# A change to a kernel

A Trainium2 kernel in Tile. Each change is traced through the code before it is run; then its result is given, and at the end why.

## The inputs

From the reference program:

~~~python
D_MODEL = 2048
BATCH = 1
SEQ = 256
DEPTH = 1
CHUNK = 64
QUERY_BLOCK = 128
SB_HEADS = 8
SB_HEAD_DIM = 128
MLA_HEADS = 8
MLA_NOPE_DIM = 128
MLA_ROPE_DIM = 64
MLA_V_DIM = 128
MLA_Q_RANK = 768
MLA_KV_RANK = 512
N_BRANCHES = 2
D_FF = -(-8 * D_MODEL // (3 * 256)) * 256
ROPE_THETA = 10000.0
NORM_EPS = 1e-6
NEG_INF = -1e30
SB_WIDTH = SB_HEADS * SB_HEAD_DIM
MLA_QK_DIM = MLA_NOPE_DIM + MLA_ROPE_DIM
IN_WIDTHS = [SB_WIDTH, SB_WIDTH, SB_WIDTH, MLA_Q_RANK, MLA_KV_RANK, MLA_ROPE_DIM, N_BRANCHES * D_MODEL]
D_IN = int(sum(IN_WIDTHS))
IN_OFFSETS = [int(o) for o in np.cumsum(IN_WIDTHS)[:-1]]
DA_HEADS = 4
DA_HD = 64
DA_W = DA_HEADS * 2 * DA_HD
SW_HEADS = 8
SW_KV = 2
SW_HD = 64
WINDOW = 128
SW_QW = SW_HEADS * SW_HD
SW_KW = SW_KV * SW_HD
MB_HEADS = 8
MB_HD = 64
MB_W = MB_HEADS * MB_HD
MB_BLOCK = 256
MB_TOPK = 3
MB_CHUNK = 32
Q_BLOCK = 128
N_BUCKETS = 32
MAX_DIST = 128
N_ATT_HEADS = DA_HEADS + SW_HEADS + MB_HEADS
N_BRANCH = 3
D_FF_2 = 5632
CONV_W = 3
def setup_inputs(seed=0):
    out = dict(first_inputs(seed))
    for name, value in second_inputs(seed + 1).items():
        if name != "x":
            out[name + "_2"] = value
    return out
def setup_inputs(seed=0):
    import zlib
    import numpy as np
    out = dict(_drawn_inputs(seed))
    spreads = {}
    factors = {'lam_q1_2': 153.881,
     'lam_k1_2': 2.769,
     'diff_subln_g_2': 18.718,
     'sinks_2': 44.238,
     'pre_mix_g_2': 3.103,
     'post_mix_g_2': 5.252,
     'pre_ffn_g_2': 4.31,
     'post_ffn_g_2': 68.028,
     'conv_b_2': 4.388,
     'lam_q2_2': 8.0,
     'lam_k2_2': 7.381}
    for name, (base, spread) in spreads.items():
        noise = np.random.default_rng([zlib.crc32(name.encode()), seed]).standard_normal(out[name].shape)
        drawn = base * np.exp(spread * noise) if base else spread * noise
        out[name] = __import__('jax').numpy.asarray(drawn.astype(out[name].dtype))
    for name, factor in factors.items():
        out[name] = (out[name] * factor).astype(out[name].dtype)
    return out
~~~

## The kernel

This version passes the check below. Parts that the changes do not touch are left out, as marked.

~~~python
import math
from contextlib import ExitStack
import numpy as np
import concourse.bass as bass
import concourse.bacc as bacc
import concourse.tile as tile
from concourse import mybir
from concourse.bass_utils import run_bass_kernel_spmd
F32 = mybir.dt.float32
F32R = mybir.dt.float32r
BF16 = mybir.dt.bfloat16
I32 = mybir.dt.int32
AF = mybir.ActivationFunctionType
OP = mybir.AluOpType
PSUM = bass.MemoryType.PSUM
P = 128
T = 256
NT = T // P
D = 2048
KD = D // P
FF = 5632
KF = FF // P
EPS = 1e-6
BIG = 1e30
LAM_INIT = 0.8 - 0.6 * math.exp(-0.3 * 0)
MAGIC = 1.5 * 2.0**23
def _two_pi():
    parts, rest = [], 2 * math.pi
    for i in range(4):
        step = 2.0 ** (-9 - 12 * i)
        c = math.floor(rest / step) * step
        parts.append(c)
        rest -= c
    return parts
TWO_PI = _two_pi()
G_BUFS = 64
PIECE = 1024
LOOK_DMA = 7
LOOK_SPLIT = 3
class Groups:
    def __init__(self):
        self.names, self.arrays, self.sizes = {}, {}, {}
    def add(self, key, w, col_groups, moving=()):
        flat, where, off = [], [], 0
        k = w.shape[0] // P
        w3 = w.reshape(k, P, w.shape[1])
        for i, cols in enumerate(col_groups):
            width = sum(b - a for a, b in cols)
            offs = []
            pk = PIECE // width
            for k0 in range(0, k, pk):
                kn = min(pk, k - k0)
                part = np.concatenate([w3[k0 : k0 + kn, :, a:b] for a, b in cols], axis=2)
                if i in moving:
                    part = np.concatenate([part[:, :, 0::2], part[:, :, 1::2]], axis=2)
                flat.append(np.ascontiguousarray(part.transpose(1, 0, 2)).reshape(-1))
                offs.append((off, k0, kn))
                off += P * kn * width
            where.append((width, offs))
        self.arrays["w_" + key] = np.concatenate(flat)
        self.sizes[key] = where
def heads(a, n, step, width, off=0):
    return [(a + i * step + off, a + i * step + off + width) for i in range(n)]
def span(a, n, w=512):
    return [[(a + i * w, a + (i + 1) * w)] for i in range(n)]
def column(v):
    return np.ascontiguousarray(v.reshape(-1, P).T)
def lay_out(x):
    g = Groups()
# ... lines 70 to 91 left out
        w2,
        span(0, 4, 256) + span(1024, 1) + swq + [[(2048, 2304)]]
        + span(2304, 4, 256) + span(3328, 1) + span(3840, 12),
        moving=(4, *range(12, 25)),
    )
    g.add("oa", x["w_oa_2"][0], span(0, 4), moving=range(4))
    perm = [h for i in range(4) for h in (i, 4 + i)]
    ob = x["w_ob_2"][0].reshape(8, 64, D)[perm].reshape(512, D)
    g.add("ob", ob, span(0, 4), moving=range(4))
    g.add("oc", x["w_oc_2"][0], span(0, 4), moving=range(4))
    g.add("out2", x["w_out_2"][0], span(0, 4), moving=range(4))
    g.add("up", x["w_up_2"][0], both)
    g.add("dn2", x["w_down_2"][0], span(0, 4), moving=range(4))
    a = g.arrays
    xx = x["x"][0]
    a["x_nat"] = np.ascontiguousarray(xx.reshape(NT, P, D).transpose(1, 0, 2))
    a["pos"] = np.ascontiguousarray(x["positions"][0].reshape(NT, P).T)
    cols, where = [], {}
    n = 0
    for name, v in [
        ("pre1", x["norm_pre_mix"][0]), ("qn", x["q_norm"][0]), ("kvn", x["kv_norm"][0]),
        ("ffn1", x["norm_pre_ffn"][0]), ("pre2", x["pre_mix_g_2"][0]), ("ffn2", x["pre_ffn_g_2"][0]),
        ("sub", x["diff_subln_g_2"][0]),
        ("cb", x["conv_b_2"][0]), ("cw0", x["conv_w_2"][0, 0]), ("cw1", x["conv_w_2"][0, 1]),
        ("cw2", x["conv_w_2"][0, 2]),
    ]:
        c = column(v)
        where[name] = n
        n += c.shape[1]
        cols.append(c)
    a["colv"] = np.ascontiguousarray(np.concatenate(cols, axis=1))
    a["bgates"] = np.ascontiguousarray(np.concatenate([x["b_gate"][0], x["b_gate_2"][0]])).reshape(1, -1)
    a["rows"] = np.ascontiguousarray(
        np.stack([x["norm_post_mix"][0], x["norm_post_ffn"][0], x["post_mix_g_2"][0], x["post_ffn_g_2"][0]])
    )
    a["lams"] = np.ascontiguousarray(
        np.concatenate([x["lam_q1_2"][0], x["lam_k1_2"][0], x["lam_q2_2"][0], x["lam_k2_2"][0], x["sinks_2"][0]])
    ).reshape(1, -1)
    tab = np.zeros((P, P), np.float32)
    tab[:32, :20] = x["rel_bias_table_2"]
# ... lines 132 to 134 left out
def consts(a):
# ... lines 136 to 141 left out
    mla = np.where((j[None, :] >= 192) & (i[:, None] < 64), np.float32(BIG), np.float32(0))
    a["c_mat"] = np.ascontiguousarray(np.concatenate([ident, low, neg1, strict, mla], axis=1).astype(np.float32))
    half = 32
    a["c_freq"] = np.tile(inv_freq(half)[None, :], (P, 1))
# ... lines 146 to 153 left out
def inv_freq(half):
    bits = FREQ_BITS
    assert len(bits) == half
    return np.array(bits, np.uint32).view(np.float32)
FREQ_BITS = [
# ... lines 159 to 163 left out
BUCKET_EDGES = [
# ... lines 165 to 167 left out
def rel_bucket(d):
    return np.searchsorted(np.array(BUCKET_EDGES), d, side="right") - 1
class Group:
    def __init__(self, key, idx, act, evac, kind="w", pre=None, hook=None, after=None):
        self.key, self.idx, self.act, self.evac = key, idx, act, evac
        self.kind, self.pre, self.hook, self.after = kind, pre, hook, after
        self.twin = self.of = self.ps = self.started = None
class Net:
    def __init__(self, ctx, tc, dram, sizes, colpos, out):
        self.tc, self.nc = tc, tc.nc
        self.dram, self.sizes, self.colpos, self.out = dram, sizes, colpos, out
        pool = lambda name, bufs, **k: ctx.enter_context(tc.tile_pool(name=name, bufs=bufs, **k))
        self.cpool = pool("c", 1)
        self.wpool = pool("w", 4)
        self.spool = pool("s", 24)
        self.mpool = pool("m", 4)
        self.gpool = pool("g", G_BUFS)
        self.pm = pool("pm", 4, space=PSUM)
        self.pa = pool("pa", 4, space=PSUM)
        self.n = 0
        self.queue, self.active, self.tail = [], [], []
        self.order, self.dma_at, self.split_at = [], 0, 0
        self.raws, self.wts = {}, {}
        self.mg = [None] * 4
    def name(self, s):
        self.n += 1
        return f"{s}_{self.n}"
    def g(self, s="g", dt=F32, shape=(P, 512)):
        return self.gpool.tile(list(shape), dt, tag="g", name=self.name(s))
    def pair(self, s):
        t = self.g(s, F32R)
        v = t.rearrange("p (t s b) -> p s t b", t=NT, s=2)
        return v[:, 0], v[:, 1], t
    def halves(self, s):
        t = self.g(s, F32R)
        return t[:, 0:T], t[:, T : 2 * T], t
    def aux(self, s="aux"):
        return self.pa.tile([P, 512], F32, tag="aux", name=self.name(s))
    def small(self, w=2, s="st"):
        t = self.spool.tile([P, 16], F32, tag="st", name=self.name(s))
        return t[:, 0:w]
    def const(self, shape, s, dt=F32):
        return self.cpool.tile(list(shape), dt, name=s)
    def col(self, name, i):
        c = self.colpos[name] + i
        return self.colv[:, c : c + 1]
    def add_side(self, gens):
        self.queue.extend(gens)
    def step(self, width=2):
        while len(self.active) < width and self.queue:
            self.active.append(self.queue.pop(0))
        if self.active:
            gen = self.active.pop(0)
            try:
                next(gen)
                self.active.append(gen)
            except StopIteration:
                pass
    def drain_side(self):
        self.flush_tail()
        while self.active or self.queue:
            self.step()
    def add_tail(self, gen, after=None):
        self.tail.append((gen, after))
    def tail_step(self):
        old, self.tail = self.tail, []
        for gen, after in old:
            try:
                next(gen)
                self.tail.append((gen, after))
            except StopIteration:
                if after:
                    after()
    def flush_tail(self):
        while self.tail:
            self.tail_step()
    def load_piece(self, i):
        g, kp = self.order[i]
        width, offs = self.sizes[g.key][g.idx]
        off, k0, kn = offs[kp]
        n = kn * width
        if i in (0, 2, 4, 6):
            self.load_x(i // 2)
        if i == 8:
            self.nc.sync.dma_start(self.colv[:, KD:], self.dram["colv"][:, KD:])
            self.nc.sync.dma_start(self.cmat[:, P:], self.dram["c_mat"][:, P:])
        raw = self.wpool.tile([P, PIECE], F32, tag="raw", name=self.name("raw"))
        src = self.dram["w_" + g.key][off : off + P * n].rearrange("(p n) -> p n", p=P)
        self.nc.sync.dma_start(raw[:, :n], src)
        self.raws[i] = (raw, n, kn, width)
    def load_x(self, j):
        for t in range(NT):
            c = slice(j * 512, (j + 1) * 512)
            self.nc.sync.dma_start(self.res[:, t, c], self.dram["x_nat"][:, t, c])
    def split_piece(self, i):
        raw, n, kn, width = self.raws.pop(i)
        hi = self.wpool.tile([P, PIECE], F32R, tag="hi", name=self.name("hi"))
        lo = self.wpool.tile([P, PIECE], F32R, tag="lo", name=self.name("lo"))
        self.nc.scalar.copy(hi[:, :n], raw[:, :n])
        self.nc.vector.tensor_tensor(lo[:, :n], raw[:, :n], hi[:, :n].bitcast(F32), op=OP.subtract)
        self.wts[i] = tuple(t[:, :n].rearrange("p (k c) -> p k c", k=kn) for t in (hi, lo)) + (width,)
    def load_ahead(self, i):
        while self.dma_at < min(len(self.order), i + LOOK_DMA + 1):
            self.load_piece(self.dma_at)
            self.dma_at += 1
    def split_ahead(self, i):
        while self.split_at < min(len(self.order), i + LOOK_SPLIT + 1):
            self.split_piece(self.split_at)
            self.split_at += 1
    def pieces(self, g):
        return len(self.sizes[g.key][g.idx][1])
    def run(self, groups):
        i = 0
        while i < len(groups):
            g = groups[i]
            if g.twin is None:
                self.order += [(g, kp) for kp in range(self.pieces(g))]
                i += 1
            else:
                assert g.twin is groups[i + 1]
                self.order += [(g, 0), (g.twin, 0), (g, 1), (g.twin, 1), (g, 2), (g, 3), (g.twin, 2), (g.twin, 3)]
                i += 2
        slot = 0
        for i, (g, kp) in enumerate(self.order):
            self.load_ahead(i)
            if kp == 0:
                if g.pre:
                    g.pre()
                g.ps = [self.pm.tile([P, 512], F32, tag="mm", name=self.name("mm")) for _ in range(2)]
                g.started = set()
                slot = 0 if g.hook else slot
            self.split_ahead(i)
            last = kp + 1 == self.pieces(g)
# ... lines 301 to 304 left out
            if last:
                gen = g.evac(g.ps)
                if gen is not None:
                    self.add_tail(gen, g.after)
                elif g.after:
                    g.after()
            self.tail_step()
            self.step()
    def hook_of(self, g):
        return g.hook or (g.of.hook if g.of else None)
    def multiply(self, g, kp, wt, last):
        hi, lo, width = wt
        kn, ps = hi.shape[1], g.ps
        k0 = self.sizes[g.key][g.idx][1][kp][1]
# ... lines 319 to 343 left out
class Blocks(Net):
# ... lines 345 to 359 left out
        self.sums = self.const([P, NT, 4], "sums")
# ... lines 361 to 372 left out
    def cast_masks(self):
        self.nc.vector.tensor_copy(self.ident_bf, self.ident)
        self.low_r = self.const([P, P], "low_r", F32R)
        self.nc.vector.tensor_copy(self.low_r, self.low)
        self.nc.vector.tensor_copy(self.strict_bf, self.cmat[:, 384:512])
    def warm(self, n):
        ps = self.aux("warm")
        rhs = self.idle[:, None, :].to_broadcast([P, 4, P])
        for _ in range(n):
            self.nc.tensor.matmul(ps.rearrange("p (a b) -> p a b", a=4), lhsT=self.idle, rhs=rhs, start=True, stop=True)
    def rstd(self, ss, n, w=NT):
        y, r = self.small(w), self.small(w, "r")
        self.nc.vector.tensor_scalar(y, ss, 1.0 / n, EPS, op0=OP.mult, op1=OP.add)
        self.nc.gpsimd.tensor_tensor(r, y, self.mhalf[:, 0:w], op=OP.pow)
        return r
    def sum_sq(self, src, acc):
        junk = self.g("junk")
        self.nc.scalar.activation(junk[:, 0 : src.shape[-1]], src, AF.Square, accum_out=acc)
    def stats(self, j):
        for t in range(NT):
            self.sum_sq(self.res[:, t, j * 512 : (j + 1) * 512], self.sums[:, t, j : j + 1])
    def total(self, n):
        ss = self.small()
        self.nc.vector.tensor_reduce(ss, self.sums, axis=mybir.AxisListType.X, op=OP.add)
        return self.rstd(ss, n)
    def diagonal(self, r):
        diag = self.mpool.tile([P, T], F32, tag="m", name=self.name("dg"))
        for t in range(NT):
            self.nc.vector.tensor_scalar(
                diag[:, t * P : (t + 1) * P], self.ident, r[:, t : t + 1], -1.0, op0=OP.mult, op1=OP.mult
            )
        return diag
    def broadcast_r(self, diag, qscale, step):
        nc = self.nc
        ps = self.aux("rb")
        nc.tensor.matmul(ps[:, 0:T], lhsT=self.neg1, rhs=diag, start=True, stop=True)
        nc.scalar.copy(self.rbc, ps[:, 0:T])
        if qscale is not None:
            form = lambda x: x.rearrange("p (t b) -> p t b", t=NT)
            nc.vector.tensor_scalar(form(self.rbq)[:, :, ::step], form(ps[:, 0:T]), qscale, None, op0=OP.mult)
    def split_act(self, dst, src, scale=None):
        nc = self.nc
        hi, lo = dst[0:2]
        if len(hi.shape) == 3:
            src = src.rearrange("p (t b) -> p t b", t=NT)
        if scale is None:
            nc.scalar.copy(hi, src)
            nc.vector.tensor_tensor(lo, src, hi.bitcast(F32), op=OP.subtract)
        else:
            nc.scalar.activation(hi, src, AF.Copy, scale=scale)
            nc.vector.scalar_tensor_tensor(lo, src, scale, hi.bitcast(F32), op0=OP.mult, op1=OP.subtract)
    def normed_tile(self, k, gname):
        ps = self.aux("tr")
        for t in range(NT):
            self.nc.tensor.transpose(ps[:, t * P : (t + 1) * P], self.res[:, t, k * P : (k + 1) * P], self.ident)
        u = self.pair("u")
        self.split_act(u, ps[:, 0:T], self.col(gname, k))
        return u
    def load_rows(self, i):
        self.gain = [self.g("gain") for _ in range(4)]
        for j in range(4):
            src = self.dram["rows"][i : i + 1, j * 512 : (j + 1) * 512].partition_broadcast(P)
            self.nc.gpsimd.dma_start(self.gain[j], src)
    def post_evac(self, j):
        def f(ps):
            tiles = [self.g("mg") for _ in range(NT)]
            for t in range(NT):
                self.sum_sq(ps[t], self.sums[:, t, j : j + 1])
                v = 1 - t
                self.nc.vector.tensor_tensor(tiles[v], ps[v], self.gain[j], op=OP.mult)
            self.gain[j] = None
            self.mg[j] = tiles
        return f
    def residual(self, j, r, t, half=None, dve=True):
        h = self.res[:, t, j * 512 : (j + 1) * 512]
        m = self.mg[j][t]
        if half is not None:
            h, m = (x[:, half * 256 : half * 256 + 256] for x in (h, m))
        if dve:
            self.nc.vector.scalar_tensor_tensor(h, m, r[:, t : t + 1], h, op0=OP.mult, op1=OP.add)
        else:
            self.nc.scalar.activation(m, m, AF.Copy, scale=r[:, t : t + 1])
            self.nc.gpsimd.tensor_tensor(h, h, m, op=OP.add)
    def renorm(self, first, gname, qscale, update=True, twin=None, step=1):
        self.u = [None] * KD
        if twin:
            first.twin, twin.of = twin, first
        units = {0: 1, 1: 2, 3: 3} if twin else {0: 1, 2: 2, 4: 3}
        sums = {1: 0, 3: 1, 4: 2, 5: 3}
        def unit(q):
            if update and q == 0:
                for half in range(2):
                    for t in range(NT):
                        self.residual(q, self.rpost, t, half)
            for k in range(4 * q, 4 * q + 4):
                self.u[k] = self.normed_tile(k, gname)
        def pre():
            self.r_ready = False
            if update:
                self.warm(12)
                self.rpost = self.total(D)
            unit(0)
            if not update:
                self.warm(4)
            ready(1)
        def ready(q):
            if update and q < 4:
                self.residual(q, self.rpost, 1, dve=False)
                self.residual(q, self.rpost, 0)
        def late():
            for q in range(4):
                self.stats(q)
                yield
            self.rpre = self.total(D)
            yield from broadcast()
        def broadcast():
            diag = self.diagonal(self.rpre)
            yield
            self.broadcast_r(diag, qscale, step)
            self.r_ready = True
        def hook(p):
            if p in units:
                unit(units[p])
                ready(units[p] + 1)
            if p == 5 and twin:
                self.add_tail(late())
            if not twin:
                if p in sums:
                    self.stats(sums[p])
                if p == 6:
                    self.rpre = self.total(D)
                if p == 7:
                    self.add_tail(broadcast())
        first.pre, first.hook = pre, hook
    def put_o(self, ps, name, scale=None):
        o = self.pair(name)
        self.split_act(o, ps[:, 0:T], scale)
        return o
    def stick_head(self, h):
        nc = self.nc
        q, k = self.sq[h], self.sk[h]
        v = [self.sv[h // 4][t][:, (h % 4) * P : (h % 4) * P + P] for t in range(NT)]
        z = self.aux("z")
        nc.tensor.matmul(z[:, 0:T], lhsT=k[:, 0:P], rhs=q, start=True, stop=False, skip_group_check=True)
        nc.tensor.matmul(z[:, T:384], lhsT=k[:, P:T], rhs=q[:, P:T], start=False, stop=False, skip_group_check=True)
        for c in (0, T):
            nc.tensor.matmul(z[:, c : c + P], lhsT=self.ident_bf, rhs=self.strict_bf, start=False, stop=False, skip_group_check=True)
        zz = z[:, 0:384]
        a = self.g("a")[:, 0:384]
        nc.scalar.activation(a, zz, AF.Abs)
        nc.scalar.activation(a, a, AF.Exp, scale=-1.0)
        nc.scalar.activation(a, a, AF.Ln, bias=self.ones)
        sp = self.g("sp")[:, 0:384]
        nc.vector.scalar_tensor_tensor(sp, zz, 0.0, a, op0=OP.max, op1=OP.add)
        parts = [self.g("sp", F32R)[:, 0:384] for _ in range(2)]
        self.split_act(parts, sp)
        yield
        for x in parts:
            nc.tensor.matmul(zz, lhsT=self.low_r, rhs=x, start=False, stop=False, skip_group_check=True)
        nc.tensor.matmul(z[:, P:T], lhsT=self.neg1, rhs=sp[:, T:384], start=False, stop=True, skip_group_check=True)
        w = self.g("w")[:, 0:384]
        nc.scalar.activation(w, zz, AF.Exp)
        yield
        self.o_sb[h] = self.put_o(self.weigh(v, w), "osb")
    def weigh(self, v, w, ps=None, rows=slice(0, P)):
        nc = self.nc
        ps = self.aux("o") if ps is None else ps
        nc.tensor.matmul(ps[rows, 0:T], lhsT=v[0], rhs=w[:, 0:T], start=True, stop=False, skip_group_check=True)
        nc.tensor.matmul(ps[rows, P:T], lhsT=v[1], rhs=w[:, T:384], start=False, stop=True, skip_group_check=True)
        return ps
    def score_pair(self, pair):
        nc = self.nc
        banks = [self.aux("s") for _ in pair]
        n = len(pair[0])
        for c, w, qs, start in ((0, T, slice(P, T), True), (T, P, slice(0, P), False)):
            for i in range(n):
                for s, parts in zip(banks, pair):
                    q, k = parts[i]
                    nc.tensor.matmul(
                        s[:, c : c + w], lhsT=q[:, qs], rhs=k[:, 0:w], start=start and i == 0,
                        stop=i == n - 1, skip_group_check=True,
                    )
        return banks
# ... lines 556 to 572 left out
    def divide(self, e, c):
        for i, (a, w) in enumerate(((0, T), (T, P))):
            self.nc.vector.tensor_scalar(e[:, a : a + w], e[:, a : a + w], c[:, i : i + 1], None, op0=OP.mult)
    def turn(self, e, step=1):
        nc = self.nc
        ps = self.aux("pt")
        for dst, src in ((0, 2), (1, 0), (2, 1)):
            nc.tensor.transpose(ps[:, dst * P : (dst + 1) * P], e[:, src * P : (src + 1) * P], self.ident)
        pt = self.g("pt")[:, 0:384]
        form = lambda x: x.rearrange("p (a b) -> p a b", a=3)
        nc.vector.tensor_copy(form(pt), form(ps[:, 0:384])[:, :, ::step])
        return pt
    def inverse(self, sm):
        c = self.small()
        self.nc.vector.reciprocal(c, sm)
        return c
# ... lines 589 to 608 left out
    def bias_tile(self, h):
        m = self.mpool.tile([P, T], F32, tag="m", name=self.name("m"))
        src = bass.AP(self.bias.tensor, self.bias.offset + h * 384, [[1, P], [1, T]])
        self.nc.gpsimd.dma_start(m, src)
        return m
    def diff_head(self, h):
# ... lines 615 to 620 left out
        for i, s in enumerate(banks):
# ... lines 622 to 625 left out
            else:
                cl = self.small()
                nc.vector.tensor_scalar(cl, c, self.nlam, None, op0=OP.mult)
                for j, (a, w) in enumerate(((0, T), (T, P))):
                    nc.vector.scalar_tensor_tensor(
                        es[0][:, a : a + w], e[:, a : a + w], cl[:, j : j + 1], es[0][:, a : a + w], op0=OP.mult, op1=OP.add
                    )
            es.append(e)
            yield
        w = self.turn(es[0], -1)
        yield
        v = [self.dv[t][:, h * P : (h + 1) * P] for t in range(NT)]
        ps = self.aux("on")
        for j, (lhs, val, start) in enumerate(((w[:, 0:P], v[0], True), (w[:, P:T], v[0], False), (w[:, T:384], v[1], False))):
            c = P * min(j, 1)
            nc.tensor.matmul(ps[:, c : c + P], lhsT=lhs, rhs=val, start=start, stop=j != 1, skip_group_check=True)
        ss = self.small()
        for t in range(NT):
            self.sum_sq(ps[:, t * P : (t + 1) * P], ss[:, t : t + 1])
        r = self.rstd(ss, P)
        on = self.g("on")
# ... lines 647 to 653 left out
    def soft_pair(self, qs, ks, masks, vs, out, i, name, floors=None, sinks=None):
# ... lines 655 to 657 left out
        es = []
        bs = [slice(64 * j, 64 * j + 64) for j in range(2)]
        banks = self.score_pair([[(qs[b], ks[b])] for b in bs])
        for j, s in enumerate(banks):
            e, mn, sm = self.softmax(s, ms[j], floors[j] if floors else None)
            if sinks:
                x = self.small()
                nc.scalar.activation(x, mn, AF.Exp, bias=sinks[j])
                nc.vector.tensor_tensor(sm, sm, x, op=OP.add)
            self.divide(e, self.inverse(sm))
            es.append(e)
            yield
        ws = []
        for j in range(2):
            ws.append(self.turn(es[j], -1))
            yield
        ps = self.aux("o")
        for j in range(2):
            self.weigh(vs[j], ws[j], ps, slice(64 * j, 64 * j + 64))
        out[i] = self.put_o(ps, name)
    def evac_rows(self, store, i, scale=None):
        def f(ps):
            tiles = []
            for t in range(NT):
                o = self.g("nat")
                if scale is None:
                    self.nc.scalar.copy(o, ps[t])
                else:
                    self.nc.scalar.activation(o, ps[t], AF.Copy, scale=self.rpre[:, t : t + 1])
                tiles.append(o)
            store[i] = tiles
        return f
    def gather(self, ps, name, scale=None, n=2, step=1):
        nc = self.nc
        low, o = self.g("low"), self.g(name)
        for i in range(n):
            c = slice(i * T, (i + 1) * T)
            a, b = (ps[i][:, j * T : (j + 1) * T].rearrange("p (b t) -> p t b", t=NT) for j in range(2))
            lc, oc = (x[:, c].rearrange("p (t b) -> p t b", t=NT) for x in (low, o))
            if scale is None:
                nc.scalar.copy(lc, b)
                nc.vector.tensor_tensor(oc[:, :, ::step], a, lc, op=OP.add)
            else:
                nc.scalar.mul(lc, b, scale)
                nc.vector.scalar_tensor_tensor(oc, a, scale, lc, op0=OP.mult, op1=OP.add)
        return o
    def scale_r(self, o, rb, n=2):
        o3 = o[:, 0 : n * T].rearrange("p (n t) -> p n t", n=n)
        self.nc.gpsimd.tensor_tensor(o3, o3, rb[:, None, :].to_broadcast([P, n, T]), op=OP.mult)
    def gathered(self, ps, name, rb, n=2, step=1):
        o = self.gather(ps, name, n=n, step=step)
        yield
        while not self.r_ready:
            yield
        self.scale_r(o, rb, n)
        return o
    def evac_cols(self, store, i, mult, step=1):
        def f(ps):
            if mult is None or isinstance(mult, float):
                o = self.gather(ps, "tr", mult)
            else:
                o = yield from self.gathered(ps, "tr", mult, step=step)
            for n in range(2):
                store[2 * i + n] = o[:, n * T : (n + 1) * T]
            store["pair", i] = o
        return f
    def rope_tables(self):
# ... lines 725 to 732 left out
        for t in range(NT):
            nc.vector.tensor_scalar(r[:, t * 32 : (t + 1) * 32], self.freq, posf[:, t : t + 1], None, op0=OP.mult)
        def rounded(dst, src, scale):
            nc.vector.tensor_scalar(dst, src, scale, MAGIC, op0=OP.mult, op1=OP.add)
            nc.vector.tensor_scalar(dst, dst, MAGIC, None, op0=OP.subtract)
        def take(m, c):
            nc.vector.scalar_tensor_tensor(r, m, -c, r, op0=OP.mult, op1=OP.add)
# ... lines 740 to 760 left out
    def rotate(self, dst, src, t, n):
        nc = self.nc
        a, b = (self.g("ro")[:, 0 : n * 64].rearrange("p (h x j) -> p h x j", h=n, x=2) for _ in range(2))
        for o, which in ((a, 1), (b, 0)):
            f = self.trig[:, which, t * 32 : (t + 1) * 32][:, None, None, :].to_broadcast([P, n, 2, 32])
            nc.vector.tensor_tensor(o, src, f, op=OP.mult)
        nc.vector.tensor_tensor(dst[:, :, 0], a[:, :, 0], b[:, :, 1], op=OP.subtract)
        nc.vector.tensor_tensor(dst[:, :, 1], a[:, :, 1], b[:, :, 0], op=OP.add)
    def latents(self):
        nc = self.nc
        qa, qb, kv = self.lat["qa"], self.lat["qb"], self.lat["kv"]
        ss = self.small(2 * NT + NT)
        for t in range(NT):
            self.sum_sq(qa[t], ss[:, t : t + 1])
            self.sum_sq(qb[t][:, 0:256], ss[:, NT + t : NT + t + 1])
        yield
        for t in range(NT):
            self.sum_sq(kv[t], ss[:, 2 * NT + t : 2 * NT + t + 1])
        nc.vector.tensor_tensor(ss[:, 0:NT], ss[:, 0:NT], ss[:, NT : 2 * NT], op=OP.add)
        rq, rk = self.rstd(ss[:, 0:NT], 768), self.rstd(ss[:, 2 * NT :], 512)
        kr = self.g("kr")
        for t in range(NT):
            yield
            for src, r in ((qa[t], rq), (qb[t][:, 0:256], rq), (kv[t], rk)):
                nc.vector.tensor_scalar(src, src, r[:, t : t + 1], None, op0=OP.mult)
            yield
            for c in range(2):
                dst = kr[:, t * P + 64 * c : t * P + 64 * c + 64].rearrange("p (h x j) -> p h x j", h=1, x=2)
                self.rotate(dst, qb[t][:, 256:320].rearrange("p (h x j) -> p h x j", h=1, x=2), t, 1)
        for _ in range(2):
            yield
        cols = [(qa, c, "qn", c) for c in range(4)] + [(qb, c, "qn", 4 + c) for c in range(2)]
        cols += [(kv, c, "kvn", c) for c in range(4)]
        self.ql, self.kl = [], []
        for i, (src, c, gname, k) in enumerate(cols):
            ps = self.aux("lt")
            for t in range(NT):
                nc.tensor.transpose(ps[:, t * P : (t + 1) * P], src[t][:, c * P : (c + 1) * P], self.ident)
            u = self.pair("lat")
            self.split_act(u, ps[:, 0:T], self.col(gname, k))
            (self.ql if gname == "qn" else self.kl).append(u)
            if i % 2:
                yield
        ps = self.aux("lt")
        for t in range(NT):
            nc.tensor.transpose(ps[:, t * P : (t + 1) * P], kr[:, t * P : (t + 1) * P], self.ident)
        self.kr = self.const([P, T], "krt")
        nc.scalar.copy(self.kr, ps[:, 0:T])
    def evac_qb(self, ps):
        tiles = []
        for t in range(NT):
            o = self.g("qb")
            self.nc.scalar.activation(o[:, 0:320], ps[t][:, 0:320], AF.Copy, scale=self.rpre[:, t : t + 1])
            tiles.append(o)
        self.lat["qb"] = tiles
    def evac_qrope(self, ps):
        self.qrot = []
        for t in range(NT):
            o = self.g("qrot")
            form = lambda x: x.rearrange("p (h x j) -> p h x j", h=8, x=2)
            self.rotate(form(o), form(ps[t]), t, 8)
            self.qrot.append(o)
    def turn_qrope(self):
        for i in range(4):
            if i % 2 == 0:
                o = self.g("qrt")
                ps = self.aux("qt")
            c = (i % 2) * T
            for t in range(NT):
                self.nc.tensor.transpose(ps[:, c + t * P : c + (t + 1) * P], self.qrot[t][:, i * P : (i + 1) * P], self.ident)
            self.mqr[i] = o[:, c : c + T]
            if i % 2:
                self.nc.scalar.mul(o, ps, -(192.0 ** -0.5))
                yield
    def split_pair(self, src, store, i):
        hi, lo = self.g("hh", F32R), self.g("hl", F32R)
        self.split_act((hi, lo), src)
        for n in range(2):
            c = slice(n * T, (n + 1) * T)
            store[2 * i + n] = (hi[:, c], lo[:, c], None)
    def gate_groups(self, key, gates, first, row, n):
        nc = self.nc
        def group(i):
            bias = []
            def pre():
                bias.append(self.g("bg"))
                src = self.dram["bgates"][0:1, row + i * 512 : row + (i + 1) * 512].partition_broadcast(P)
                nc.gpsimd.dma_start(bias[0], src)
            def evac(ps):
                tiles = []
                for t in range(NT):
                    o = self.g("gt")
                    nc.vector.scalar_tensor_tensor(o, ps[t], self.rpre[:, t : t + 1], bias[0], op0=OP.mult, op1=OP.add)
                    tiles.append(o)
                gates[i] = tiles
            return Group(key, first + i, lambda k: self.u[k], evac, "a", pre)
        return [group(i) for i in range(n)]
    def sigmoids(self, gates, n):
        for i in range(n):
            while i not in gates:
                yield
            for o in gates[i]:
                self.nc.scalar.activation(o, o, AF.Sigmoid)
            yield
    def branch_evac(self, b, j, nb, gates):
        nc = self.nc
        def evac(ps):
            m = gates[4 * b + j]
            for t in range(NT):
                nc.vector.tensor_tensor(m[t], ps[t], m[t], op=OP.mult)
            if not b:
                return
            yield
            for t in range(NT):
                nc.gpsimd.tensor_tensor(m[t], m[t], gates[4 * b - 4 + j][t], op=OP.add)
            if b < nb - 1:
                return
            for _ in range(3):
                yield
            for q in range(2):
                tr = self.aux("mt")
                for n in range(2):
                    c = slice((2 * q + n) * P, (2 * q + n + 1) * P)
                    for t in range(NT):
                        o = n * T + t * P
                        nc.tensor.transpose(tr[:, o : o + P], m[t][:, c], self.ident)
                self.split_pair(tr, self.mix, 2 * j + q)
                yield
        return evac
    def swiglu_evac(self, i):
        nc = self.nc
        def f(ps):
            o = yield from self.gathered(ps, "gu", self.rbc)
            yield
            g, u = o[:, 0:T], o[:, T : 2 * T]
            nc.scalar.activation(g, g, AF.Silu)
            yield
            nc.gpsimd.tensor_tensor(g, g, u, op=OP.mult)
            yield
            self.h[i] = self.halves("h")
            self.split_act(self.h[i], g)
        return f
    def conv_evac(self, i):
        nc = self.nc
        def f(ps):
            u = yield from self.gathered(ps, "cu", self.rbc)
            yield
            c = self.g("cc")
            parts = [(KF * n + i, u[:, n * T : (n + 1) * T], c[:, n * T : (n + 1) * T]) for n in range(2)]
            for k, un, cn in parts:
                nc.scalar.activation(cn, un, AF.Identity, bias=self.col("cb", k), scale=self.col("cw2", k))
            yield
            for k, un, cn in parts:
                for s, w in ((1, "cw1"), (2, "cw0")):
                    nc.vector.scalar_tensor_tensor(
                        cn[:, s:T], un[:, 0 : T - s], self.col(w, k), cn[:, s:T], op0=OP.mult, op1=OP.add
                    )
            yield
            g, v = c[:, 0:T], c[:, T : 2 * T]
            nc.scalar.activation(g, g, AF.Gelu_apprx_tanh)
            yield
            nc.gpsimd.tensor_tensor(g, g, v, op=OP.mult)
            yield
            self.h[i] = self.halves("h")
            self.split_act(self.h[i], g)
        return f
    def ffn(self, key_up, key_dn, evac, gname, row):
        self.h = [None] * KF
        ups = [Group(key_up, i, lambda k: self.u[k], evac(i)) for i in range(KF)]
        self.renorm(ups[0], gname, None, twin=ups[1])
        dns = [Group(key_dn, j, lambda k: self.h[k], self.post_evac(j), "a") for j in range(4)]
        dns[0].pre = lambda: self.load_rows(row)
        return ups + dns
    def mix_out(self, branches, gates, key_out, row):
        self.mix = [None] * KD
        gs = []
        for j in range(4):
            for b, (key, o) in enumerate(branches):
                gs.append(Group(key, j, lambda k, o=o: o[k], self.branch_evac(b, j, len(branches), gates), "a"))
        outs = [Group(key_out, j, lambda k: self.mix[k], self.post_evac(j), "a") for j in range(4)]
        outs[0].pre = lambda: self.load_rows(row)
        return gs, outs
    def block1(self):
        nc = self.nc
        u = lambda k: self.u[k]
        self.lat, self.sv, self.mv = {}, {}, {}
        self.sq, self.sk, self.mq, self.mk, self.mqr = {}, {}, {}, {}, {}
        gates = {}
        self.o_sb, self.o_mla = [None] * 8, [None] * 8
        gs = [
            Group("in1", 0, u, self.evac_rows(self.lat, "qa", 1), "a"),
            Group("in1", 1, u, self.evac_qb, "a"),
            Group("in1", 2, u, self.evac_rows(self.lat, "kv", 1), "a", after=lambda: self.add_side([self.latents()])),
        ]
        self.renorm(gs[0], "pre1", P ** -0.5, update=False)
        gs += [Group("in1", 3 + i, u, self.evac_rows(self.sv, i, 1), "a") for i in range(2)]
        gs += [Group("in1", 5 + i, u, self.evac_cols(self.sq, i, self.rbq)) for i in range(4)]
        gs += [Group("in1", 9 + i, u, self.evac_cols(self.sk, i, self.rbc)) for i in range(4)]
        def stick():
            self.drain_side()
            nc.scalar.preload_act_table_set("natural_log_exp_and_others")
            self.add_side([self.stick_head(h) for h in range(8)])
        ql, kl = (lambda k: self.ql[k]), (lambda k: self.kl[k])
        gs += [Group("uq", i, ql, self.evac_cols(self.mq, i, -(192.0 ** -0.5))) for i in range(4)]
        gs[-4].pre = stick
        gs += [Group("uq", 4, ql, self.evac_qrope, "a", after=lambda: self.add_side([self.turn_qrope()]))]
        gs += [Group("ukv", i, kl, self.evac_cols(self.mk, i, None)) for i in range(4)]
        gs += [Group("ukv", 4 + i, kl, self.evac_rows(self.mv, i), "a") for i in range(2)]
        heads = [self.mla_pair(i) for i in range(4)]
        gs[-1].after = lambda: self.add_side(heads + [self.sigmoids(gates, 8)])
        gs += self.gate_groups("in1", gates, 13, 0, 8)
        mixes, outs = self.mix_out([("osb", self.o_sb), ("omla", self.o_mla)], gates, "out1", 0)
        mixes[0].pre = self.drain_side
        ffn = self.ffn("gu", "dn1", self.swiglu_evac, "ffn1", 1)
        ffn[-2].after = lambda: self.add_side([self.bias_rows()])
        return gs + mixes + outs + ffn
    def bias_rows(self):
        nc, d = self.nc, self.dram
        tab, hot, mask = self.g("tab"), self.g("hot"), self.g("bm")
        self.lams = self.g("lams")[:, 0:264]
# ... lines 981 to 986 left out
        ps = self.aux("bias")
        nc.tensor.matmul(ps[:, 0:384], lhsT=tab[:, 0:P], rhs=hot[:, 0:384], start=True, stop=True)
        nc.vector.tensor_tensor(mask[:, 0:384], ps[:, 0:384], mask[:, 0:384], op=OP.add)
        self.bias = self.tc.dram_tile([20, 384], F32, name="bias")
        nc.gpsimd.dma_start(self.bias, mask[0:20, 0:384])
    def scalars(self):
# ... lines 993 to 1001 left out
        nc.scalar.activation(s[:, 0:2], s[:, 0:2], AF.Exp)
        nc.vector.tensor_tensor(s[:, 2:3], s[:, 1:2], s[:, 0:1], op=OP.subtract)
        nc.vector.tensor_scalar(s[:, 2:3], s[:, 2:3], LAM_INIT, None, op0=OP.subtract)
        nc.vector.tensor_scalar(s[:, 3:4], self.col("sub", 0), 1.0 - LAM_INIT, None, op0=OP.mult)
# ... lines 1006 to 1009 left out
    def evac_sw(self, ps):
        o = yield from self.gathered(ps, "sw", self.rbc)
        self.swk = o[:, 0:T]
        yield
        sv, p = self.g("sv"), self.aux("sv")
        for t in range(NT):
            c = slice(t * P, (t + 1) * P)
            self.nc.tensor.transpose(p[:, c], o[:, T + t * P : T + (t + 1) * P], self.ident)
        self.nc.scalar.copy(sv[:, 0:T], p[:, 0:T])
        self.swv = [sv[:, t * P : (t + 1) * P] for t in range(NT)]
    def block2(self):
# ... lines 1021 to 1025 left out
        def diffs():
            self.dq, self.dk, self.dv = dq, dk, dv[0]
            self.scalars()
            self.add_side([self.diff_head(h) for h in range(4)])
        def windows():
            gens = []
            for i in range(4):
                vs = [[self.swv[t][:, 64 * j : 64 * j + 64] for t in range(NT)] for j in range(2)]
                hs = (i, 4 + i)
                gens.append(
                    self.soft_pair(
                        sq[i], self.swk, [4 + h for h in hs], vs, self.o_b, i, "ob",
                        floors=[self.sinks[:, 1, h : h + 1] for h in hs], sinks=[self.sinks[:, 0, h : h + 1] for h in hs],
                    )
                )
            self.add_side(gens)
        def mobas():
            gens = []
            for i in range(4):
                hs = (2 * i, 2 * i + 1)
                vs = [[bv[0][t][:, 64 * h : 64 * h + 64] for t in range(NT)] for h in hs]
                gens.append(self.soft_pair(bq[i], bk[i], [12 + h for h in hs], vs, self.o_c, i, "oc"))
            self.add_side(gens + [self.sigmoids(gates, 12)])
        gs = [
            Group("in2", 0, u, self.evac_cols(dq, 0, self.rbq, -1)),
            Group("in2", 1, u, self.evac_cols(dq, 1, self.rbq, -1)),
            Group("in2", 2, u, self.evac_cols(dk, 0, self.rbc)),
            Group("in2", 3, u, self.evac_cols(dk, 1, self.rbc)),
            Group("in2", 4, u, self.evac_rows(dv, 0, 1), "a", after=diffs),
            Group("in2", 5, u, self.evac_cols(sq, 0, self.rbq, -1)),
            Group("in2", 6, u, self.evac_cols(sq, 1, self.rbq, -1)),
            Group("in2", 7, u, self.evac_sw, after=windows),
            Group("in2", 8, u, self.evac_cols(bq, 0, self.rbq, -1)),
            Group("in2", 9, u, self.evac_cols(bq, 1, self.rbq, -1)),
            Group("in2", 10, u, self.evac_cols(bk, 0, self.rbc)),
            Group("in2", 11, u, self.evac_cols(bk, 1, self.rbc)),
            Group("in2", 12, u, self.evac_rows(bv, 0, 1), "a", after=mobas),
        ]
        self.renorm(gs[0], "pre2", -0.125, twin=gs[1], step=-1)
        gs += self.gate_groups("in2", gates, 13, 4096, 12)
        mixes, outs = self.mix_out([("oa", self.o_a), ("ob", self.o_b), ("oc", self.o_c)], gates, "out2", 2)
        mixes[0].pre = self.drain_side
        return gs + mixes + outs + self.ffn("up", "dn2", self.conv_evac, "ffn2", 3)
    def finish(self):
        r = self.total(D)
        for j in range(4):
            for t in range(NT):
                self.residual(j, r, t, dve=t == 0 or j >= 2)
                c = slice(j * 512, (j + 1) * 512)
                self.nc.sync.dma_start(self.out[t * P : (t + 1) * P, c], self.res[:, t, c])
    def build(self):
        self.setup()
        self.add_side([self.rope_tables()])
        groups = self.block1() + self.block2()
        groups[-1].after = self.finish
        self.run(groups)
def kernel(**inputs):
    arrays, sizes, colpos = lay_out({k: np.asarray(v) for k, v in inputs.items()})
    nc = bacc.Bacc("TRN2", target_bir_lowering=False, num_devices=1)
    dram = {
        n: nc.dram_tensor(n, a.shape, mybir.dt.from_np(a.dtype), kind="ExternalInput").ap() for n, a in arrays.items()
    }
    out = nc.dram_tensor("out", (T, D), F32, kind="ExternalOutput").ap()
    with tile.TileContext(nc) as tc, ExitStack() as ctx:
        ctx.enter_context(tc.manual_schedule())
        Blocks(ctx, tc, dram, sizes, colpos, out).build()
    r = run_bass_kernel_spmd(nc, [arrays], core_ids=[0])
    return r.results[0]["out"].reshape(1, T, D)
~~~

## The check

Each version is built for the chip and then run in the instruction-level simulator with its race detector on. The run must end, and the outputs must be finite and agree with the reference within bounds. A version can fail by a data race, a semaphore race, a deadlock, NaN or inf, wrong values, a read of memory that it has not written, or a refusal by the build. The simulator fills memory that was never written with NaN and refuses most reads of bytes that still belong to an earlier tile. Tile gives a tile its slot at its first write; tiles of one tag take their slots in the order in which the code first writes them, while other ready work may be reordered; a deadlock over slots is found when the kernel is built.

## Change 1, to the kernel above

~~~diff
--- before.py
+++ after.py
@@ -104,6 +104,7 @@
     g.add("dn2", x["w_down_2"][0], span(0, 4), moving=range(4))
     a = g.arrays
     xx = x["x"][0]
+    a["x_t"] = np.ascontiguousarray(xx.reshape(T, KD // 2, 2, P).transpose(1, 3, 2, 0)).reshape(KD // 2, P, 2 * T)
     a["x_nat"] = np.ascontiguousarray(xx.reshape(NT, P, D).transpose(1, 0, 2))
     a["pos"] = np.ascontiguousarray(x["positions"][0].reshape(NT, P).T)
     cols, where = [], {}
@@ -189,6 +190,7 @@
         self.order, self.dma_at, self.split_at = [], 0, 0
         self.raws, self.wts = {}, {}
         self.mg = [None] * 4
+        self.xt = []
     def name(self, s):
         self.n += 1
         return f"{s}_{self.n}"
@@ -246,9 +248,12 @@
         width, offs = self.sizes[g.key][g.idx]
         off, k0, kn = offs[kp]
         n = kn * width
-        if i in (0, 2, 4, 6):
-            self.load_x(i // 2)
-        if i == 8:
+        if i < 8:
+            self.xt.append(self.g("xt"))
+            self.nc.sync.dma_start(self.xt[i], self.dram["x_t"][i])
+        if 8 <= i < 12:
+            self.load_x(i - 8)
+        if i == 13:
             self.nc.sync.dma_start(self.colv[:, KD:], self.dram["colv"][:, KD:])
             self.nc.sync.dma_start(self.cmat[:, P:], self.dram["c_mat"][:, P:])
         raw = self.wpool.tile([P, PIECE], F32, tag="raw", name=self.name("raw"))
@@ -263,8 +268,13 @@
         raw, n, kn, width = self.raws.pop(i)
         hi = self.wpool.tile([P, PIECE], F32R, tag="hi", name=self.name("hi"))
         lo = self.wpool.tile([P, PIECE], F32R, tag="lo", name=self.name("lo"))
-        self.nc.scalar.copy(hi[:, :n], raw[:, :n])
-        self.nc.vector.tensor_tensor(lo[:, :n], raw[:, :n], hi[:, :n].bitcast(F32), op=OP.subtract)
+        if i < KD // 2:
+            for k in (2 * i, 2 * i + 1):
+                self.u[k] = self.first_tile(k)
+        step = n // 2 if i == 0 else n
+        for c in (slice(a, a + step) for a in range(0, n, step)):
+            self.nc.scalar.copy(hi[:, c], raw[:, c])
+            self.nc.vector.tensor_tensor(lo[:, c], raw[:, c], hi[:, c].bitcast(F32), op=OP.subtract)
         self.wts[i] = tuple(t[:, :n].rearrange("p (k c) -> p k c", k=kn) for t in (hi, lo)) + (width,)
     def load_ahead(self, i):
         while self.dma_at < min(len(self.order), i + LOOK_DMA + 1):
@@ -428,6 +438,10 @@
         u = self.pair("u")
         self.split_act(u, ps[:, 0:T], self.col(gname, k))
         return u
+    def first_tile(self, k):
+        u = self.pair("u")
+        self.split_act(u, self.xt[k // 2][:, (k % 2) * T : (k % 2 + 1) * T], self.col("pre1", k))
+        return u
     def load_rows(self, i):
         self.gain = [self.g("gain") for _ in range(4)]
         for j in range(4):
@@ -453,56 +467,50 @@
         else:
             self.nc.scalar.activation(m, m, AF.Copy, scale=r[:, t : t + 1])
             self.nc.gpsimd.tensor_tensor(h, h, m, op=OP.add)
-    def renorm(self, first, gname, qscale, update=True, twin=None, step=1):
-        self.u = [None] * KD
-        if twin:
-            first.twin, twin.of = twin, first
-        units = {0: 1, 1: 2, 3: 3} if twin else {0: 1, 2: 2, 4: 3}
-        sums = {1: 0, 3: 1, 4: 2, 5: 3}
+    def broadcast(self, qscale, step):
+        diag = self.diagonal(self.rpre)
+        yield
+        self.broadcast_r(diag, qscale, step)
+        self.r_ready = True
+    def late(self, qscale, step=1):
+        for q in range(4):
+            self.stats(q)
+            yield
+        self.rpre = self.total(D)
+        yield from self.broadcast(qscale, step)
+    def opening(self, first, qscale):
+        def pre():
+            self.u, self.rpre, self.r_ready = [None] * KD, None, False
+        def hook(p):
+            if p == 6:
+                self.add_tail(self.late(qscale))
+        first.pre, first.hook = pre, hook
+    def renorm(self, first, twin, gname, qscale, step=1):
+        first.twin, twin.of = twin, first
+        units = {0: 1, 1: 2, 3: 3}
         def unit(q):
-            if update and q == 0:
+            if q == 0:
                 for half in range(2):
                     for t in range(NT):
                         self.residual(q, self.rpost, t, half)
             for k in range(4 * q, 4 * q + 4):
                 self.u[k] = self.normed_tile(k, gname)
         def pre():
-            self.r_ready = False
-            if update:
-                self.warm(12)
-                self.rpost = self.total(D)
+            self.u, self.rpre, self.r_ready = [None] * KD, None, False
+            self.warm(12)
+            self.rpost = self.total(D)
             unit(0)
-            if not update:
-                self.warm(4)
             ready(1)
         def ready(q):
-            if update and q < 4:
+            if q < 4:
                 self.residual(q, self.rpost, 1, dve=False)
                 self.residual(q, self.rpost, 0)
-        def late():
-            for q in range(4):
-                self.stats(q)
-                yield
-            self.rpre = self.total(D)
-            yield from broadcast()
-        def broadcast():
-            diag = self.diagonal(self.rpre)
-            yield
-            self.broadcast_r(diag, qscale, step)
-            self.r_ready = True
         def hook(p):
             if p in units:
                 unit(units[p])
                 ready(units[p] + 1)
-            if p == 5 and twin:
-                self.add_tail(late())
-            if not twin:
-                if p in sums:
-                    self.stats(sums[p])
-                if p == 6:
-                    self.rpre = self.total(D)
-                if p == 7:
-                    self.add_tail(broadcast())
+            if p == 5:
+                self.add_tail(self.late(qscale, step))
         first.pre, first.hook = pre, hook
     def put_o(self, ps, name, scale=None):
         o = self.pair(name)
@@ -677,6 +685,8 @@
         out[i] = self.put_o(ps, name)
     def evac_rows(self, store, i, scale=None):
         def f(ps):
+            while scale is not None and self.rpre is None:
+                yield
             tiles = []
             for t in range(NT):
                 o = self.g("nat")
@@ -927,7 +937,7 @@
     def ffn(self, key_up, key_dn, evac, gname, row):
         self.h = [None] * KF
         ups = [Group(key_up, i, lambda k: self.u[k], evac(i)) for i in range(KF)]
-        self.renorm(ups[0], gname, None, twin=ups[1])
+        self.renorm(ups[0], ups[1], gname, None)
         dns = [Group(key_dn, j, lambda k: self.h[k], self.post_evac(j), "a") for j in range(4)]
         dns[0].pre = lambda: self.load_rows(row)
         return ups + dns
@@ -952,7 +962,7 @@
             Group("in1", 1, u, self.evac_qb, "a"),
             Group("in1", 2, u, self.evac_rows(self.lat, "kv", 1), "a", after=lambda: self.add_side([self.latents()])),
         ]
-        self.renorm(gs[0], "pre1", P ** -0.5, update=False)
+        self.opening(gs[0], P ** -0.5)
         gs += [Group("in1", 3 + i, u, self.evac_rows(self.sv, i, 1), "a") for i in range(2)]
         gs += [Group("in1", 5 + i, u, self.evac_cols(self.sq, i, self.rbq)) for i in range(4)]
         gs += [Group("in1", 9 + i, u, self.evac_cols(self.sk, i, self.rbc)) for i in range(4)]
@@ -1061,7 +1071,7 @@
             Group("in2", 11, u, self.evac_cols(bk, 1, self.rbc)),
             Group("in2", 12, u, self.evac_rows(bv, 0, 1), "a", after=mobas),
         ]
-        self.renorm(gs[0], "pre2", -0.125, twin=gs[1], step=-1)
+        self.renorm(gs[0], gs[1], "pre2", -0.125, step=-1)
         gs += self.gate_groups("in2", gates, 13, 4096, 12)
         mixes, outs = self.mix_out([("oa", self.o_a), ("ob", self.o_b), ("oc", self.o_c)], gates, "out2", 2)
         mixes[0].pre = self.drain_side
~~~

### Trace

1. The hunks, in order.
- lay_out: new DRAM array x_t, shape (8,128,512).
- Net init: `self.xt = []`.
- load_piece: for i<8, a g-tag tile and a DMA from x_t. `load_x` moves to pieces 8..11, and the colv/cmat remainder moves to piece 13.
- split_piece: makes u[2i] and u[2i+1] for i<8, and piece 0 is split in two column halves.
- `first_tile`: scales xt by pre1 into a pair tile.
- `broadcast`, `late` and `opening` become methods. `renorm` is twin-only, and u, rpre and r_ready are reset in pre.
- evac_rows: becomes a generator that waits for rpre.
- Three call sites follow.

2. Layout of x_t. `xx.reshape(T, KD // 2, 2, P).transpose(1, 3, 2, 0)` gives (8,128,2,256), reshaped to (8,128,512). Row p of x_t[i], columns (k%2)*256+tok, holds x[tok, k*128+p] with i=k//2. The old transposes placed token t*128+b at column t*P+b, since x_nat stores token t*128+p at [p,t]. The two layouts are the same. The source [128,512] matches the g tile (P,512), both F32.

3. `first_tile` operands. `self.pair("u")` gives hi as [128,2,128]. split_act rearranges the 256-column source to (t b), so shapes agree. The source is now SBUF instead of PSUM, which ScalarE and VectorE may both read. The scale is a [P,1] column, colv 0..15. Who writes those? The remainder load covers only `[:, KD:]`, and the old pre read pre1 columns 0..3 at iteration 0, before the piece-8 load. setup is partly left out; the printed lines fit a setup load of the first KD columns.

4. Is self.u present when split_piece assigns it? Iteration 0 runs load_ahead(0) (pieces 0..7, no use of u), then `g.pre()` sets `[None] * KD`, then split_ahead(0) splits 0..3 and fills u[0..7]. Iteration 4 splits piece 7 and fills u[14], u[15]. Group 0 has width 512 under kind "a", so pk=2 and there are 8 pieces; piece i multiplies k=2i and 2i+1, always made earlier. The reset is inside pre, so nothing clears it afterwards until the next norm.

5. Slots and the sync queue. The queue order is xt0, raw0, ... xt3, raw3, xt4, raw4. raw4 needs raw0 released by split 0, which needs xt0, raw0 and colv. All are ahead of raw4. raw7 needs split 3, which needs xt3 and raw3, also ahead. load_x(0) sits behind raw7, and no split 0..7 reads res. No cycle. The g tag adds 8 xt tiles to 16 u tiles, 24 of 64 at the opening.

6. `self.xt` keeps its handles to the end. Would that pin 8 slots during the FFN? There u needs 16 tiles and h 44, so 60 are live. The old code also keeps self.u, self.h, mg and gain handles into the down groups: 16+44+8+4=72, over 64. Slots therefore cannot depend on Python handles; release follows the last accessor. xt's last reader is split 7, so this closes.

7. Piece 0 halves. n=1024, step=512: slices 0..512 and 512..1024 cover all of hi and lo. For other i, step=n gives one slice. Each subtraction reads the hi slice just written, and Tile orders that across engines.

8. Timing of the norm. Pieces 8..11 load res at iterations 1..4. `hook(p)` at p==6 adds late; assuming the left-out run lines count one slot per piece, its steps run at iterations 6, 7, 8, 9 (stats 0..3) and at 10 (total, diagonal), then broadcast_r at 11. All of res is written by DMAs emitted before iteration 6. If the hook comes after the tail by one piece, everything shifts by one without harm.

9. Evacuation of group 0 ends iteration 7. The tail is [late, evac0]. evac0 yields at 7, 8 and 9. At 10 late sets rpre first and evac0 then copies. Meanwhile group 1 holds the other two of the four pm banks. With width 320, pk=3 and 6 pieces, it spans 8..13. Group 2 starts at 14 and needs group 0's banks, whose readers were emitted at 10. No PSUM cycle.

10. evac_qb still reads `self.rpre[:, t : t + 1]` with no wait. It is called at iteration 13, after rpre at 10, so None is not indexed. Latents start after group 2, with lat["qa"] already stored.

11. rpre is reset in every twin renorm. Readers afterwards among the evacuations are evac_rows with scale (waits) and the gate evacuations, both well beyond the opening twin. late is again added at p==5 there. In the FFN no evacuation reads rpre. The q/k columns wait on r_ready.

12. evac_rows with scale None (mv) is also a generator now. add_tail is followed at once by `self.tail_step()`, so it finishes in the same iteration and `after` fires there. drain_side flushes tails, so stick and the mixes see finished stores.

13. The late remainder of colv and cmat. Piece 13 is loaded by load_ahead(6), formerly load_ahead(1). neg1 is read by broadcast_r at 11, after it. "qn", "kvn" and "sub" columns come far later. cast_masks reads low and strict from cmat[:, P:]; its caller is not printed. The printed users of its results are stick heads, far later. If the left-out part of rope_tables called it in an early step (iterations 1..5), it would read unwritten bytes. That cannot be decided from the printed lines, and nothing printed shows such a read.

14. Removed work: the transposes and `warm(4)` vanish along with their aux banks. Tile rebuilds the waits. Warm only wrote a scratch bank. The Trainium skill's TensorE page makes the clock gate a matter of speed, not of values.

15. step and qscale: opening passes P**-0.5 with step 1 as before; in2 passes -0.125 and -1; ffn passes None and 1. Masks and signs are unchanged.

16. Weighing: no fault is established. The riskiest new access is the wait-free rpre read in evac_qb, together with evac_rows of group 0. It is closed by late setting rpre at iteration 10, before 13. The residual doubt is the unseen caller of cast_masks against the later cmat load. The forecast is a pass.

Verdict before the run: it passes the check (chance of passing: 82 in 100).

### Result

The version deadlocked.

~~~text
DeadlockException: Deadlock detected!
Tile raw_12_126 (needed by I-127, InstDMACopy from kernel.py::261) is waiting for a slot of tag 'raw' of pool 'w' (bufs=4); all of that tag's slots are held by raw_10_122, raw_4_110, raw_6_114, raw_8_118.
If the tiles on a line above must be live at the same time, raise bufs= for their tag or give some of them another tag.
  line 1099, in kernel: with tile.TileContext(nc) as tc, ExitStack() as ctx:
~~~

## Trying a fix

The first line says that the DMA I-127 into raw_12 waits, with raw_4, raw_6, raw_8 and raw_10 holding all four `raw` slots. `load_piece` draws an xt name before each raw name, so these are likely pieces 0 to 3, and raw_12 piece 4. `load_ahead(0)` writes all eight xt tiles of tag `g` in code before `split_piece(0)` writes u[0], also tag `g`. First writes of one tag keep code order, so u[0] waits for xt[5] to xt[7]. Their DMAs sit behind raw_12 on the sync queue. The copy that helps free raw_4 follows `first_tile` on ScalarE: a cycle, set off by `self.xt.append(self.g("xt"))`. All xt DMAs must precede the fifth raw DMA. Two per piece supply this; a separate tag would need 16 KiB more per partition.

~~~diff
--- before.py
+++ after.py
@@ -249,7 +249,8 @@
         off, k0, kn = offs[kp]
         n = kn * width
-        if i < 8:
-            self.xt.append(self.g("xt"))
-            self.nc.sync.dma_start(self.xt[i], self.dram["x_t"][i])
+        if i < 4:
+            for j in (2 * i, 2 * i + 1):
+                self.xt.append(self.g("xt"))
+                self.nc.sync.dma_start(self.xt[j], self.dram["x_t"][j])
         if 8 <= i < 12:
             self.load_x(i - 8)
~~~

The sync queue now reads xt0, xt1, raw of piece 0, and so on to xt7 before the raw of piece 3. When piece 4 needs a slot, every earlier first write of tag `g` by a DMA is already ahead, so split 0 can free one. The same 8 xt tiles and 16 u tiles take 24 of 64 slots, with no new space. What remains is the unprinted caller of `cast_masks` against the later cmat load, hidden until now. Chance of passing: 84 in 100.

The patched version passed the check.

The pass bears out that xt loads behind the fifth raw load closed the cycle, since only the xt loads moved, and the patch cures the fault; the patched version was not run on a chip. The raw loads of pieces 0 to 3 now queue behind one to four more xt loads. The piece numbers rest on the left-out `setup`. "would need 16 KiB more" holds for eight slots; a separate tag with fewer, another place to mend, needs less.

## Why change 1 failed

The deciding rule comes from the check: tiles of one tag are first written in code order, even when slots are free.

Before the change these lines were protected because `load_x` wrote x into `res`, so no printed load on the sync queue first-wrote a g tile.

On a chip. The build stops while the instructions are being ordered, so no program exists and nothing reaches a chip.

The trace in hindsight. Step 5 went wrong where it ends "No cycle". It counted the inputs of the split but not the slot of its output, the `u` tile from `self.pair("u")`, which shares `tag="g"` with xt.

It then closed the tag with "24 of 64", assuming that free slots suffice. Listing the first writes of the tag in code order would have shown the fault: `LOOK_DMA = 7` makes `load_ahead(0)` run through piece 7, while `pool("w", 4)` stops the sync queue at piece 4.

Step 6 examined only when xt slots are released, not when they are first taken. Step 16 named the `rpre` read in `evac_qb` as the riskiest access and kept the caller of `cast_masks` as the residual doubt. The patched version leaves both as they were and passed; the new g tile on the sync queue was the risk.

To carry over. When a change lets a DMA queue first-write tiles of a shared tag between loads that wait for slots of another tag, list the first writes of the shared tag in code order. Then check that no load ahead of one of them on that queue needs work that first-writes a later tile of the tag.
